# A change to a kernel

A Trainium2 kernel in raw Bass. Each change is traced through the code before it is run; then its result is given, and at the end why.

## The inputs

From the reference program:

~~~python
D_MODEL = 1024
BATCH = 1
SEQ = 256
DEPTH = 2
N_BRANCH = 4
A_HEADS = 4
A_HEAD_DIM = 128
A_WIDTH = A_HEADS * A_HEAD_DIM
IDX_HEADS = 4
IDX_DIM = 64
TOPK_MAX = 256
CB_WIDTH = 512
CB_CONV = 31
CC_WIDTH = 512
CC_CONV = 3
SB_HEADS = 4
SB_HEAD_DIM = 128
SB_WIDTH = SB_HEADS * SB_HEAD_DIM
D_FF = 2816
FFN_CONV = 3
ROPE_THETA = 500000.0
ROT_FRACTION_DIV = 4
BLOCK_Q = 128
NORM_EPS = 1e-6
SPLIT_SIZES = (A_WIDTH, A_WIDTH, A_WIDTH, IDX_HEADS * IDX_DIM, IDX_DIM, IDX_HEADS,
               2 * CB_WIDTH, 3 * CC_WIDTH, 3 * SB_WIDTH, N_BRANCH * D_MODEL)
N_IN = sum(SPLIT_SIZES)
RMS_EPS = 1e-6
Q_BLOCK = 128
MLA_HEADS = 4
MLA_NOPE = 64
MLA_ROPE = 32
MLA_V = 64
MLA_Q_LORA = 256
MLA_KV_LORA = 128
MLA_WIDTH = MLA_HEADS * MLA_V
ROPE_THETA_2 = 10000.0
GDN_HEADS = 4
GDN_DK = 128
GDN_DV = 128
GDN_CONV = 4
GDN_CHUNK = 64
GDN_WIDTH = GDN_HEADS * GDN_DV
MOBA_HEADS = 4
MOBA_DH = 64
MOBA_BLOCK = 256
MOBA_TOPK = 3
MOBA_WIDTH = MOBA_HEADS * MOBA_DH
T5_BUCKETS = 32
def setup_inputs(seed=0):
    out = dict(first_inputs(seed))
    for name, value in second_inputs(seed + 1).items():
        if name != "x":
            out[name + "_2"] = value
    return out
def setup_inputs(seed=0):
    import zlib
    import numpy as np
    out = dict(_drawn_inputs(seed))
    spreads = {}
    factors = {'g_qa': 6.894,
     'g_ka': 6.419,
     'cb_ln_b': 5.441,
     'norm_w_2': 8.0,
     'mla_q_norm_2': 8.0,
     'mla_w_uq_2': 2.901,
     'mla_kv_norm_2': 8.0,
     'gdn_norm_w_2': 8.0,
     't5_table_2': 4.911,
     'final_norm_w_2': 2.782}
    for name, (base, spread) in spreads.items():
        noise = np.random.default_rng([zlib.crc32(name.encode()), seed]).standard_normal(out[name].shape)
        drawn = base * np.exp(spread * noise) if base else spread * noise
        out[name] = __import__('jax').numpy.asarray(drawn.astype(out[name].dtype))
    for name, factor in factors.items():
        out[name] = (out[name] * factor).astype(out[name].dtype)
    return out
~~~

## The kernel

This version passes the check below. Parts that the changes do not touch are left out, as marked.

~~~python
from contextlib import ExitStack
import numpy as np
import concourse.bass as bass
from concourse import mybir
F32 = mybir.dt.float32
F32R = mybir.dt.float32r
I32 = mybir.dt.int32
ALU = mybir.AluOpType
ACT = mybir.ActivationFunctionType
AX = mybir.AxisListType
P = 128
S = 256
D = 1024
L = 2
# ... lines 15 to 17 left out
PART = 2 * 512
NPART = 4
# ... lines 20 to 49 left out
def mix0(l):
    return l * (MIX_PARTS + FFN_PARTS)
def ffn0(l):
    return mix0(l) + MIX_PARTS
def two0(l):
    return mix0(L) + l * TWO_PARTS
# ... lines 56 to 75 left out
def by_place(plan):
    out = {}
    for task, places in plan.items():
        for step, place in enumerate(places):
            out.setdefault(place, []).append((task, step))
    return out
MIX_AT, TWO_AT = by_place(MIX_PLAN), by_place(TWO_PLAN)
class Tasks:
    def __init__(self, **programs):
        self.programs = {n: (g, next(g, None)) for n, g in programs.items()}
    def run(self, steps):
        for task, step in steps:
            g, due = self.programs.get(task, (None, None))
# ... lines 89 to 94 left out
        self.sems, self.table, self.bank, self.left = sems, {}, {}, {}
        self.first = True
# ... lines 97 to 99 left out
    def up(self, name):
        self.count[name] += 1
        return self.sems[name], 1
    def now(self, name):
        return self.sems[name], self.count[name]
    def put(self, name, *key):
        self.table[key] = self.now(name)
    def at(self, *key):
        return self.table.get(key, (None, 0)) if self.first else self.table[key]
# ... lines 109 to 114 left out
SEMS = ("hi.a", "lo.v", "first.p", "second.p", "init.v",
        "norm.a", "norm.v", "norm.g", "norm.p", "mix.a", "mix.v", "ffn.a", "ffn.v", "two.a", "two.v",
        "tables.v", "tables.a", "tables.p", "conv.p", "conv.a", "conv.v", "conv.g",
        "indexer.p", "indexer.a", "indexer.v", "indexer.g", "sparse.p", "sparse.a", "sparse.v", "sparse.g",
# ... lines 119 to 125 stand in the diff
        def sb(name, shape, dt=F32):
            return ctx.enter_context(nc.sbuf_tensor(name, shape, dt))
        def sem(name):
            return ctx.enter_context(nc.semaphore("s_" + name.replace(".", "_")))
        banks = [ctx.enter_context(nc.psum_tensor(f"bank{i}", [P, 512], F32)) for i in range(8)]
        ring = sb("ring", [P, NSLOT, SLOT])
        whi = sb("whi", [P, NPART, PART], F32R)
        wlo = sb("wlo", [P, NPART, PART], F32R)
# ... lines 134 to 136 left out
        hhi = sb("hhi", [P, 8, S], F32R)
        hlo = sb("hlo", [P, 8, S], F32R)
# ... lines 139 to 143 left out
        xn = sb("xn", [P, 2, D])
        st = sb("st", [P, 512])
        sgb = sb("sgb", [P, 4, S])
        tab = sb("tab", [32, 4])
        ptb = sb("ptb", [P, 3, 4, 128])
        pt = [[ptb[:, 0], None], [ptb[:, 1], ptb[:, 2]]]
        first = ExitStack()
        fhi = first.enter_context(nc.sbuf_tensor("fhi", [P, 2, 4, S], F32R))
        flo = first.enter_context(nc.sbuf_tensor("flo", [P, 2, 4, S], F32R))
        w1 = first.enter_context(nc.sbuf_tensor("w1", [P, 18568], F32))
        first.close()
        second = ExitStack()
        second.enter_context(nc.sbuf_tensor("below", [P, 13312], F32))
# ... lines 157 to 174 left out
        def cols(h):
            return slice(h * P, h * P + P)
# ... lines 177 to 189 left out
        toepS = part1(13320, 512)[0:4]
        rt = blocks(part1(14344, 192))
        gains = part1(15368, 640)
# ... lines 193 to 198 stand in the diff
        fy, fsg = A1.rearrange("p (c s) -> p c s", c=4), B1.rearrange("p (c s) -> p c s", c=4)
        F = [(fhi[:, q], flo[:, q]) for q in range(2)]
        big = part2(0, 8192)
# ... lines 202 to 223 left out
        qc, kc, vc = (c4(big[:, o * S:(o + 4) * S]) for o in (8, 12, 16))
# ... lines 225 to 253 left out
        SEM = {n: sem(n) for n in SEMS}
        DMA = {n: sem("dma_" + n) for n in DMAS}
        s_slot = [sem(f"slot{i}") for i in range(NSLOT)]
        V = Values(SEM)
        up, now, put, at = V.up, V.now, V.put, V.at
# ... lines 259 to 261 left out
        def prm(name, layer, a0=0, a1=None):
            o, n = PL[name]
            o += layer * NPL
            return par[:, o + a0:o + (n if a1 is None else a1)]
# ... lines 266 to 272 left out
        ident = con("ident")
# ... lines 274 to 320 left out
        def part_raw(j):
            i, k0, k1, c0, c1 = parts[j]
            _, k, n = loads[i]
            return ring[:, i % NSLOT, 0:k * n].rearrange("p (k n) -> p k n", k=k)[:, k0:k1, c0:c1]
        def part_of(buf, j):
            _, k0, k1, c0, c1 = parts[j]
            return buf[:, j % NPART, 0:(k1 - k0) * (c1 - c0)].rearrange("p (k n) -> p k n", k=k1 - k0)
# ... lines 328 to 330 left out
            def take(self, e, kind, *key):
                b = self.turn[kind] % 4 + (4 if kind == "s" else 0)
                self.turn[kind] += 1
                for left in V.left.get(self.held[b], {}).values():
                    e.wait_ge(*left)
                self.held[b], V.bank[key] = key, b
                return banks[b]
        def bank(*key):
            return banks[V.bank.get(key, 0)]
        def leave(name, *key):
            V.left.setdefault(key, {})[name] = now(name)
        def tensor(e):
            ps = Banks()
            def group(o, pairs, start=True, stop=True):
                for i, (l_, r_) in enumerate(pairs):
                    done = e.matmul(o, l_, r_, start=start and i == 0, stop=stop and i == len(pairs) - 1)
                return done
            def turn(o, i_):
                n = i_.shape[0]
# ... lines 350 to 364 stand in the diff
                if mid:
                    mid()
                low_ready(j)
                for u in range(n):
                    o = held[u // 2][:, (u % 2) * S:(u % 2) * S + S]
                    for k in range(kn):
                        done = e.matmul(o, wl[:, k, cols(u)], sh[:, k0 + k, :], start=False, stop=closes,
                                        skip_group_check=True)
                done.then_inc(*up("second.p"))
            def toks(j, held, n, src, k0, opens, closes, mid=None):
                wh, wl = part_of(whi, j), part_of(wlo, j)
                sh, sl = src
                kn = wh.shape[1]
                e.wait_ge(SEM["hi.a"], j + 1)
                for u in range(2):
                    for k in range(kn):
                        for s_ in (sh, sl):
                            done = e.matmul(held[u][:, 0:n], s_[:, k0 + k, cols(u)], wh[:, k, 0:n], stop=False,
                                            start=opens and k == 0 and s_ is sh, skip_group_check=True)
                done.then_inc(*up("first.p"))
                if mid:
                    mid()
                low_ready(j)
                for u in range(2):
                    for k in range(kn):
# ... lines 390 to 406 stand in the diff
                    bk = ps.take(e, "s", tag, "lg", l, tb, hp)
                    for j in range(2):
                        h = hp + 2 * j if rowtiles else 2 * hp + j
                        done = group(bk[:, j * nk:(j + 1) * nk], [(qT(h, tb), kT(h, 0, nk))])
# ... lines 411 to 538 left out
            hh = (hhi, hlo)
            def mix_p(l):
# ... lines 541 to 544 left out
                def between(j):
                    return lambda: side.run(MIX_AT.get(2 * (j - mix0(l)), ()))
                def behind(j):
                    side.run(MIX_AT.get(2 * (j - mix0(l)) + 1, ()))
                for name, kind, n, _ in MIX_IN:
# ... lines 550 to 557 stand in the diff
                for key, _, name, q in BRANCHES:
                    for hf in range(2):
                        held = [ps.take(e, "m", name, "gate", l, hf, i) for i in range(2)]
                        for i in range(4):
                            chans(j, held, 4, hh, 2 * i, i == 0, i == 3, between(j))
# ... lines 563 to 565 left out
                        held = [ps.take(e, "m", name, l, hf, i) for i in range(2)]
                        if key == "ya":
                            e.wait_ge(*at(key, l, 0))
                            e.wait_ge(*at(key, l, 1))
                        else:
                            e.wait_ge(*at(key, l))
                        for i in range(2):
                            chans(j, held, 4, F[q], 2 * i, i == 0, i == 1, between(j))
                            behind(j)
# ... lines 575 to 586 stand in the diff
                def down(j, i6, n):
# ... lines 588 to 594 stand in the diff
                j = ffn0(l)
                for i6 in range(6):
                    n = 4 if i6 < 5 else 2
# ... lines 598 to 611 stand in the diff
                    bk = ps.take(e, "s", "bias", h)
                    e.wait_ge(DMA["bi"], 64)
                    e.wait_ge(DMA["fl"], 16)
                    group(bk[:, 0:S], [(bufB[:, 0:128], bufA[:, h * S:(h + 1) * S])]).then_inc(*up("bias.p"))
# ... lines 616 to 735 left out
            def delta_p(l):
# ... lines 737 to 795 left out
                for c in range(4):
# ... lines 797 to 814 left out
                    if c:
                        for h in range(4):
                            e.matmul(bko[:, h * 64:h * 64 + 64], Sst[h], qg[:, h, tc], start=h == 0, stop=False,
                                     skip_group_check=True)
# ... lines 819 to 827 left out
                    for h in range(4):
                        done = e.matmul(bko[:, h * 64:h * 64 + 64], Ut[rows, tb, cols(h)],
                                        AT[rows, tb, h * P + 64 * hf:h * P + 64 * hf + 64], start=c == 0, stop=True,
                                        skip_group_check=True)
# ... lines 832 to 851 left out
            def two_p(l):
# ... lines 853 to 856 left out
                def between(j):
                    return lambda: side.run(TWO_AT.get(2 * (j - two0(l)), ()))
                def behind(j):
                    side.run(TWO_AT.get(2 * (j - two0(l)) + 1, ()))
                for name, _, _ in TWO_IN:
                    if name == "ba":
                        bk = ps.take(e, "m", name, l)
                        wh, wl = part_of(whi, j), part_of(wlo, j)
# ... lines 865 to 873 left out
                        done.then_inc(*up("second.p"))
                        j += 1
                    elif name == "cvg":
                        heldv = [ps.take(e, "m", "cv", l, i) for i in range(2)]
                        heldg = ps.take(e, "m", "cg", l)
                        for i in range(4):
                            values_and_gate(j, heldv, heldg, 2 * i, i == 0, i == 3, between(j))
                            behind(j)
                            j += 1
# ... lines 883 to 894 stand in the diff
                acc = {}
# ... lines 896 to 908 stand in the diff
                for half_ in range(2):
                    w_ = (wh, wl)[half_]
                    for u in range(4):
                        for k in range(2):
                            for s_ in ((hhi, hlo) if half_ == 0 else (hhi,)):
# ... lines 914 to 930 left out
        def scalar(e):
            cut = [0]
            def split_hi(j):
# ... lines 934 to 938 left out
                if j >= NPART:
                    e.wait_ge(SEM["first.p"], j - NPART + 1)
                    e.wait_ge(*at("lo", j - NPART))
                e.activation(part_of(whi, j), part_raw(j), ACT.Copy).then_inc(*up("hi.a"))
            def split_to(j):
                while cut[0] <= j:
# ... lines 945 to 973 stand in the diff
                for h in range(4):
                    e.activation(g[:, h], g[:, h], ACT.Exp, bias=st[:, s0 + h:s0 + h + 1],
                                 accum_out=st[:, s0 + 4 + h:s0 + 5 + h]).then_inc(*up(name))
                put(name, tag, "exp", l, tb)
            def probsT_a(name, l, tag, war):
                for tb in range(2):
# ... lines 980 to 983 left out
                    e.activation(pt[tb][0].rearrange("p h k -> p (h k)"), bk[:, :], ACT.Copy).then_inc(*up(name))
# ... lines 985 to 1013 left out
            def indexer_a(l):
                yield 0
                for tb in range(2):
                    e.wait_ge(*at("ibuf", l, tb))
                    e.activation(mk[:, tb, 0:64], ibuf[:, tb, 256:320], ACT.Square,
                                 accum_out=st[:, 16 + 2 * tb:17 + 2 * tb]).then_inc(*up("indexer.a"))
# ... lines 1020 to 1057 left out
            def stick_a(l):
# ... lines 1059 to 1081 left out
                for g in range(2):
# ... lines 1083 to 1085 left out
                    e.activation(F[0][0][:, 2 * g:2 * g + 2], two(bk[:, :]), ACT.Copy).then_inc(*up("stick.a"))
                    put("stick.a", "yd", "hi", l, g)
            def short_a(l):
                yield 3
                e.wait_ge(*at("cgate", l))
# ... lines 1091 to 1097 stand in the diff
                def copies(name, dst_of, scale=None):
                    for i in range(2):
                        bk = bank(name, l, i)
# ... lines 1101 to 1104 left out
                        e.activation(dst, bk[:, 0:dst.shape[1]], ACT.Copy, **kw).then_inc(*up("mix.a"))
# ... lines 1106 to 1149 left out
                for n_b, (key, bi, name, _) in enumerate(BRANCHES):
                    for hf in range(2):
# ... lines 1152 to 1170 left out
                        if n_b == 3 and hf == 1:
                            for q in range(2):
                                if q == 0:
                                    e.wait_ge(*at(name, "gate", l, hf))
                                e.wait_ge(*at("merged", l, 3, q))
                                e.activation(hhi[:, 2 * q:2 * q + 2], mer1[:, 2 * q:2 * q + 2], ACT.Copy).then_inc(*up("mix.a"))
                                put("mix.a", "mhi", l, q)
                        for i in range(2):
                            side.run(MIX_AT.get(2 * (j - mix0(l)), ()))
                            split_to(j + 4)
                            side.run(MIX_AT.get(2 * (j - mix0(l)) + 1, ()))
                            j += 1
                for q in range(2, 4):
# ... lines 1184 to 1190 stand in the diff
                j = ffn0(l)
                for i6 in range(6):
                    n = 4 if i6 < 5 else 2
                    for i in range(4):
                        split_to(j + 4)
                        j += 1
                    for i in range(n // 2):
                        bk = bank("gate", l, i6, i)
                        if i == 0:
                            e.wait_ge(*at("gate", l, i6))
                        e.wait_ge(*(at("gtaps", l, i6 - 1, i) if i6 else at("gpad", l)))
                        e.activation(gpad[:, i, :, 2:258], two(bk[:, :]), ACT.Copy).then_inc(*up("ffn.a"))
# ... lines 1203 to 1207 left out
                    e.wait_ge(*at("gtaps", l, i6, n // 2 - 1))
                    e.activation(fsg[:, 0:n], fy[:, 0:n], ACT.Sigmoid).then_inc(*up("ffn.a"))
                    put("ffn.a", "fsig", l, i6)
                    for i in range(n // 2):
                        e.wait_ge(*at("fy", l, i6, i))
                        if i6 > 1:
                            e.wait_ge(*at("down", l, i6 - 2, 1))
                        e.activation(F[i6 % 2][0][:, 2 * i:2 * i + 2], fy[:, 2 * i:2 * i + 2], ACT.Copy).then_inc(*up("ffn.a"))
                        put("ffn.a", "f", "hi", l, i6, i)
# ... lines 1217 to 1225 stand in the diff
                    for p_ in range(2):
                        e.wait_ge(*at("taps", l, tag, p_))
                        if i and p_ == 0:
                            e.wait_ge(*at(("kc", "qc")[i - 1], l))
                        e.activation(flat(sgb[:, 2 * p_:2 * p_ + 2]), flat((kc, qc, vc)[i][:, 2 * p_:2 * p_ + 2]),
# ... lines 1231 to 1260 left out
            def latent_a(l):
                yield 0
                for tb in range(2):
                    s0 = 16 + 8 * tb
                    e.wait_ge(*at("m0", "in", l, tb))
                    e.activation(mtmp[:, tb, 0:256], m0[:, tb, 0:256], ACT.Square,
                                 accum_out=st[:, s0:s0 + 1]).then_inc(*up("latent.a"))
                    e.activation(bufC[:, 512 + 128 * tb:640 + 128 * tb], m0[:, tb, 256:384], ACT.Square,
                                 accum_out=st[:, s0 + 1:s0 + 2]).then_inc(*up("latent.a"))
# ... lines 1270 to 1273 left out
                for c in range(2):
                    e.activation(cqT[:, c], bk[:, c * S:c * S + S], ACT.Copy,
                                 scale=prm("qn2", l, c, c + 1)).then_inc(*up("latent.a"))
# ... lines 1277 to 1372 left out
            def two_a(l):
                for k, name in enumerate(("mla_w_uq_2", "mla_w_ukv_2")):
                    src = a[name][l].rearrange("(k p) n -> p k n", p=P) if k == 0 else a[name][l]
# ... lines 1376 to 1388 left out
                for n, (name, _, _) in enumerate(TWO_IN):
# ... lines 1390 to 1418 left out
                    elif name == "cqk":
                        for i, dst in enumerate((cq, ck)):
                            if i == 0:
                                e.wait_ge(*at(name, "done", l))
                            e.activation(flat(dst), bank(name, l, i)[:, :], ACT.Copy,
                                         scale=(0.125, 1.0)[i]).then_inc(*up("two.a"))
                            leave("two.a", name, l, i)
                        put("two.a", "cqk", "in", l)
                    elif name == "cvg":
                        for tb in range(2):
                            if tb == 0:
                                e.wait_ge(*at(name, "done", l))
                            e.activation(cv[:, tb], bank("cv", l, tb)[:, 0:256], ACT.Copy).then_inc(*up("two.a"))
# ... lines 1432 to 1438 left out
                if l == L - 1:
                    e.wait_ge(*at("mla", "out", "in", l, 1))
                    e.dma_start(bufA, a["final_w"]).then_inc(DMA["fn"], 16)
                e.wait_ge(*at("z", "done", l))
# ... lines 1443 to 1449 stand in the diff
                    j += 1
            e.dma_start(posi[:, :], a["pos"]).then_inc(DMA["pos"], 16)
            e.dma_start(tab[:, :], a["t5_table_2"]).then_inc(DMA["tab"], 16)
# ... lines 1453 to 1465 stand in the diff
                c = slice(512 * nh, 512 * nh + 512)
                e.wait_ge(*at("y", 0, nh))
                e.dma_start(out[0, 0:P, c], xn[:, 0, c]).then_inc(DMA["out"], 16)
        def vector(e):
            def split_lo(j):
                if j >= len(parts):
                    return
                e.wait_ge(SEM["hi.a"], j + 1)
                if j >= NPART:
                    e.wait_ge(SEM["second.p"], j - NPART + 1)
                e.tensor_tensor(part_of(wlo, j), part_raw(j), part_of(whi, j), ALU.subtract).then_inc(*up("lo.v"))
                put("lo.v", "lo", j)
            cut = [0]
            def split_to(j):
# ... lines 1480 to 1499 stand in the diff
                        e.scalar_tensor_tensor(out=hlo[:, c + j], in0=bk[:, j * S:j * S + S],
# ... lines 1501 to 1507 stand in the diff
                e.tensor_tensor(tmp[:, 0], x1, c, ALU.mult).then_inc(*up(name))
                e.tensor_tensor(tmp[:, 1], x2, s_, ALU.mult).then_inc(*up(name))
                e.tensor_tensor(tmp[:, 2], x2, c, ALU.mult).then_inc(*up(name))
                e.tensor_tensor(tmp[:, 3], x1, s_, ALU.mult).then_inc(*up(name))
                e.wait_ge(*now(name))
                e.tensor_tensor(x1, tmp[:, 0], tmp[:, 1], ALU.subtract).then_inc(*up(name))
# ... lines 1514 to 1541 left out
            def tables_v(l):
# ... lines 1543 to 1570 left out
                for which in range(2):
                    yield 1 + 2 * which
                    src = ang
# ... lines 1574 to 1775 left out
            def short_v(l):
# ... lines 1777 to 1793 left out
                e.tensor_tensor(yc, yc, gbS, ALU.mult).then_inc(*up(name))
                put(name, "cgate", l)
# ... lines 1796 to 1811 stand in the diff
                for name, _, _, _ in MIX_IN:
                    for i in range(4):
                        side.run(MIX_AT.get(2 * (j - mix0(l)), ()))
                        split_to(j + 4)
                        side.run(MIX_AT.get(2 * (j - mix0(l)) + 1, ()))
# ... lines 1817 to 1835 left out
                def low_v(q):
                    e.wait_ge(*at("mhi", l, q))
                    e.tensor_tensor(hlo[:, 2 * q:2 * q + 2], mer1[:, 2 * q:2 * q + 2], hhi[:, 2 * q:2 * q + 2],
                                    ALU.subtract).then_inc(*up("mix.v"))
                    put("mix.v", "mlo", l, q)
                for n_b, (key, bi, name, _) in enumerate(BRANCHES):
                    for hf in range(2):
# ... lines 1843 to 1855 left out
                        for i in range(2):
# ... lines 1857 to 1870 left out
                                e.tensor_tensor(m2, m2, g2, ALU.add).then_inc(*up("mix.v"))
                                put("mix.v", "merged", l, n_b, q)
# ... lines 1873 to 1884 stand in the diff
                put("ffn.v", "gpad", l)
                for i6 in range(6):
                    n = 4 if i6 < 5 else 2
                    for i in range(4):
                        split_to(j + 4)
                        j += 1
                    for i in range(n // 2):
                        last = [None] * 2
                        e.wait_ge(*at("gpad", l, i6, i))
# ... lines 1894 to 1911 left out
                    e.wait_ge(*at("up", l, i6))
                    e.wait_ge(*now("ffn.v"))
                    for i in range(n // 2):
                        y2 = fy[:, 2 * i:2 * i + 2]
                        e.tensor_tensor(y2, y2, two(bank("up", l, i6, i)[:, :]), ALU.mult).then_inc(*up("ffn.v"))
                        leave("ffn.v", "up", l, i6, i)
                        put("ffn.v", "fy", l, i6, i)
                        e.wait_ge(*at("f", "hi", l, i6, i))
                        e.tensor_tensor(F[i6 % 2][1][:, 2 * i:2 * i + 2], y2, F[i6 % 2][0][:, 2 * i:2 * i + 2],
                                        ALU.subtract).then_inc(*up("ffn.v"))
                        put("ffn.v", "f", l, i6, i)
# ... lines 1923 to 1932 stand in the diff
                    e.wait_ge(*at("bias", h))
                    e.tensor_copy(bia[:, h, :], bank("bias", h)[:, 0:S]).then_inc(*up("bias.v"))
# ... lines 1935 to 2190 left out
            def outs_v(l):
                for step, c in enumerate(OUT_ORDER):
                    yield step
                    y2 = yT[:, 2 * c:2 * c + 2]
                    if c in (1, 2):
                        hi, lo = hhi[:, 2 * c:2 * c + 2], hlo[:, 2 * c:2 * c + 2]
# ... lines 2197 to 2205 left out
            def two_v(l):
# ... lines 2207 to 2223 left out
                        four_taps(l, ("kc", "qc", "vc").index(name), 0)
# ... lines 2225 to 2229 left out
                        put("two.v", "mgs", l)
                for i in range(2):
                    if i == 0:
# ... lines 2233 to 2262 stand in the diff
                    put("norm.v", "y", tb, nh)
        def gpsimd(e):
# ... lines 2265 to 2273 stand in the diff
                root("conv.g", st[:, 14:16], st[:, 12:14], 2)
                put("conv.g", "crs", l)
            def indexer_g(l):
# ... lines 2277 to 2328 left out
            e.wait_ge(SEM["init.v"], 2)
# ... lines 2330 to 2336 left out
            norm_g("out", 0)
        def sync(e):
            def issue(i):
# ... lines 2340 to 2346 stand in the diff
            issue(1)
            issue(2)
            e.dma_start(cst[:, 128:NCN], a["consts"][:, 128:NCN]).then_inc(DMA["c"], 16)
# ... lines 2350 to 2353 left out
            for nh in range(2):
                c = slice(512 * nh, 512 * nh + 512)
                e.wait_ge(*at("y", 1, nh))
                e.dma_start(out[0, P:2 * P, c], xn[:, 1, c]).then_inc(DMA["out"], 16)
# ... lines 2358 to 2361 left out
        V.first = False
# ... lines 2363 to 2381 left out
    def put(name, m):
        o, w = CN[name]
        c[0:m.shape[0], o:o + w] = m
# ... lines 2385 to 2415 left out
    return c, oh, np.ascontiguousarray(np.eye(P, dtype=np.float32)[::-1])
def pack_params(a):
    cols = []
# ... lines 2419 to 2460 left out
~~~

## The check

Each version is built for the chip and then run in the instruction-level simulator with its race detector on. The run must end, and the outputs must be finite and agree with the reference within bounds. A version can fail by a data race, a semaphore race, a deadlock, NaN or inf, wrong values, a read of memory that it has not written, or a refusal by the build. The simulator fills memory that was never written with NaN and refuses most reads of bytes that still belong to an earlier tile.

## Change 1, to the kernel above

~~~diff
--- before.py
+++ after.py
@@ -119,7 +119,7 @@
         "stick.p", "stick.a", "stick.v", "short.a", "short.v", "bias.p", "bias.v", "taps.a", "taps.v",
         "decay.p", "decay.a", "decay.v", "latent.p", "latent.a", "latent.v", "latent.g",
         "outs.a", "outs.v", "others.p", "others.a", "others.v", "others.g", "delta.p", "delta.a", "delta.v", "delta.g")
-DMAS = ("x", "id", "c", "p", "pos", "tab", "gn", "sc", "bi", "fl", "u", "fn", "out")
+DMAS = ("x0", "x1", "id", "c", "p", "pos", "tab", "gn", "sc", "bi", "fl", "u", "fn", "out")
 def build(nc, a, out):
     ctx = ExitStack()
     with ctx:
@@ -193,6 +193,7 @@
         mer1 = c4(part1(16008, 2048))
         qk = [heads(A1, 8), heads(B1, 8)]
         vA = blocks(vAf)
+        diag = xn[:, :, 0:P]
         xnf = xn[:, :, :].rearrange("p t n -> p (t n)")
         qkT = c4(xnf)
         wk, rl = mer1[:, 4:6, :], mer1[:, 0:4, :]
@@ -350,15 +351,19 @@
                 return e.transpose(o, i_, ident[0:n, 0:n])
             def low_ready(j):
                 e.wait_ge(*at("lo", j))
-            def chans(j, held, n, src, k0, opens, closes, mid=None):
+            def chans(j, held, n, src, k0, opens, closes, mid=None, normed=None):
                 wh, wl = part_of(whi, j), part_of(wlo, j)
                 sh, sl = src
                 kn = wh.shape[1]
                 e.wait_ge(SEM["hi.a"], j + 1)
-                for u in range(n):
-                    o = held[u // 2][:, (u % 2) * S:(u % 2) * S + S]
-                    for k in range(kn):
-                        for s_ in (sh, sl):
+                if normed:
+                    e.wait_ge(*at("hhi", *normed, k0))
+                for s_ in (sh, sl):
+                    if normed and s_ is sl:
+                        e.wait_ge(*at("hlo", *normed, k0))
+                    for u in range(n):
+                        o = held[u // 2][:, (u % 2) * S:(u % 2) * S + S]
+                        for k in range(kn):
                             done = e.matmul(o, wh[:, k, cols(u)], s_[:, k0 + k, :], stop=False, skip_group_check=True,
                                             start=opens and k == 0 and s_ is sh and u % 2 == 0)
                 done.then_inc(*up("first.p"))
@@ -390,17 +395,43 @@
                         done = e.matmul(held[u][:, 0:n], sh[:, k0 + k, cols(u)], wl[:, k, 0:n], start=False, stop=closes,
                                         skip_group_check=True)
                 done.then_inc(*up("second.p"))
+            def last_pair(j, acc, src, k0, tag, l):
+                sh, sl = src
+                for tb in range(2):
+                    for nh in range(2):
+                        wh, wl = part_of(whi, j + nh), part_of(wlo, j + nh)
+                        if tb == 0:
+                            e.wait_ge(SEM["hi.a"], j + nh + 1)
+                        for k in range(2):
+                            for s_ in (sh, sl):
+                                done = e.matmul(acc[nh][tb][:, :], s_[:, k0 + k, cols(tb)], wh[:, k, :], start=False,
+                                                stop=False, skip_group_check=True)
+                        if tb == 0:
+                            low_ready(j + nh)
+                        else:
+                            done.then_inc(*up("first.p"))
+                        for k in range(2):
+                            done = e.matmul(acc[nh][tb][:, :], sh[:, k0 + k, cols(tb)], wl[:, k, :], start=False, stop=True,
+                                            skip_group_check=True)
+                        if tb == 0:
+                            done.then_inc(*up("norm.p"))
+                            put("norm.p", "acc", tag, l, tb, nh)
+                        else:
+                            done.then_inc(*up("second.p"))
+                            put("second.p", "acc", tag, l, tb, nh)
             def norm_p(name, l):
-                e.wait_ge(DMA["id"], 16)
-                for c in range(0, 8, 2):
-                    bk = ps.take(e, "m", "nT", name, l, c)
-                    for j in range(2):
-                        for tb in range(2):
-                            if j == 0:
-                                e.wait_ge(*at("xn", name, l, tb, c // 4))
-                            done = turn(bk[:, j * S + tb * P:j * S + tb * P + P], xn[:, tb, cols(c + j)])
-                    done.then_inc(*up("norm.p"))
-                    put("norm.p", "nT", name, l, c)
+                kind = "s" if (name, l) == ("two", 1) else "m"
+                bks = {}
+                for tb in range(2):
+                    e.wait_ge(*at("diag", name, l, tb))
+                    for c in range(0, 8, 2):
+                        if tb == 0:
+                            bks[c] = ps.take(e, kind, "nT", name, l, c)
+                        for j in range(2):
+                            done = group(bks[c][:, j * S + tb * P:j * S + tb * P + P],
+                                         [(x[:, tb, cols(c + j)], diag[:, tb])])
+                        done.then_inc(*up("norm.p"))
+                        put("norm.p", "nT", name, l, tb, c)
             def logits_p(name, l, tb, tag, qT, kT, rowtiles=False):
                 nk = P * (tb + 1)
                 for hp in range(2):
@@ -550,8 +581,9 @@
                     held = [ps.take(e, "m", name, l, i) for i in range(2)]
                     for i in range(4):
                         if name == "glu_b":
-                            e.wait_ge(*at("h", "mix", l, i))
-                        (chans if kind == "chans" else toks)(j, held, n, hh, 2 * i, i == 0, i == 3, between(j))
+                            chans(j, held, n, hh, 2 * i, i == 0, i == 3, between(j), ("mix", l))
+                        else:
+                            (chans if kind == "chans" else toks)(j, held, n, hh, 2 * i, i == 0, i == 3, between(j))
                         behind(j)
                         j += 1
                     put("second.p", name, l)
@@ -575,12 +607,13 @@
                             j += 1
                         put("second.p", name, l, hf)
                 acc = [ps.take(e, "s", "merge", l, i) for i in range(4)]
-                for c in range(4):
+                for c in range(3):
                     e.wait_ge(*at("mlo", l, c))
                     for nh in range(2):
-                        toks(j, [acc[nh], acc[2 + nh]], 512, hh, 2 * c, c == 0, c == 3)
+                        toks(j, [acc[nh], acc[2 + nh]], 512, hh, 2 * c, c == 0, False)
                         j += 1
-                        put("second.p", "merge", l, nh)
+                e.wait_ge(*at("mlo", l, 3))
+                last_pair(j, [[acc[nh], acc[2 + nh]] for nh in range(2)], hh, 6, "mix", l)
             def ffn_p(l):
                 norm_p("ffn", l)
                 acc = [ps.take(e, "s", "down", l, i) for i in range(4)]
@@ -588,7 +621,7 @@
                     for k in range(0, n, 2):
                         e.wait_ge(*at("f", l, i6, k // 2))
                         for nh in range(2):
-                            toks(j, [acc[nh], acc[2 + nh]], 512, F[i6 % 2], k, i6 == 0 and k == 0, i6 == 5)
+                            toks(j, [acc[nh], acc[2 + nh]], 512, F[i6 % 2], k, i6 == 0 and k == 0, False)
                             j += 1
                             put("second.p", "down", l, i6, nh)
                     return j
@@ -598,14 +631,14 @@
                     for name in ("gate", "up"):
                         held = [ps.take(e, "m", name, l, i6, i) for i in range((n + 1) // 2)]
                         for i in range(4):
-                            if i6 == 0 and name == "gate":
-                                e.wait_ge(*at("h", "ffn", l, i))
-                            chans(j, held, n, hh, 2 * i, i == 0, i == 3)
+                            chans(j, held, n, hh, 2 * i, i == 0, i == 3,
+                                  normed=("ffn", l) if i6 == 0 and name == "gate" else None)
                             j += 1
                         put("second.p", name, l, i6)
                     if i6:
                         j = down(j, i6 - 1, 4)
-                down(j, 5, 2)
+                e.wait_ge(*at("f", l, 5, 0))
+                last_pair(j, [[acc[nh], acc[2 + nh]] for nh in range(2)], F[1], 0, "ffn", l)
             def bias_p(l):
                 for h in range(4):
                     yield h
@@ -883,12 +916,11 @@
                     else:
                         held = [ps.take(e, "m", name, l, i) for i in range(1 if name == "mg" else 2)]
                         for i in range(4):
-                            if name == "kc":
-                                e.wait_ge(*at("h", "two", l, i))
                             if name == "m0":
                                 toks(j, held, 416, hh, 2 * i, i == 0, i == 3, between(j))
                             else:
-                                chans(j, held, 2 * len(held), hh, 2 * i, i == 0, i == 3, between(j))
+                                chans(j, held, 2 * len(held), hh, 2 * i, i == 0, i == 3, between(j),
+                                      ("two", l) if name == "kc" else None)
                             behind(j)
                             j += 1
                     put("second.p", name, "done", l)
@@ -896,13 +928,15 @@
                 for n, c in enumerate(OUT_ORDER):
                     e.wait_ge(*at("fin", l, c))
                     src, k0 = {0: (W0, 0), 3: (W3, 0)}.get(c, (hh, 2 * c))
+                    if n == 3:
+                        last_pair(j, acc, src, k0, "two", l)
+                        continue
                     for nh in range(2):
                         if n == 0:
                             acc[nh] = [ps.take(e, "m", "wout", l, 2 * tb + nh) for tb in range(2)]
-                        toks(j, acc[nh], 512, src, k0, n == 0, n == 3, between(j))
+                        toks(j, acc[nh], 512, src, k0, n == 0, False, between(j))
                         behind(j)
                         j += 1
-                        put("second.p", "wout", l, nh)
             def values_and_gate(j, hv, hg, k0, opens, closes, mid):
                 wh, wl = part_of(whi, j), part_of(wlo, j)
                 e.wait_ge(SEM["hi.a"], j + 1)
@@ -945,29 +979,34 @@
                     split_hi(cut[0])
                     cut[0] += 1
             def square_a(name, l, x_in):
-                for tb, nh in ((0, 0), (1, 0), (0, 1), (1, 1)):
-                    c = slice(512 * nh, 512 * nh + 512)
-                    q = 2 * tb + nh
-                    e.wait_ge(*x_in(tb, nh))
-                    e.activation(xn[:, tb, c], x[:, tb, c], ACT.Square, scale=1.0 / 32,
-                                 accum_out=st[:, q:q + 1]).then_inc(*up("norm.a"))
-                put("norm.a", "xsq", name, l)
-            def norm_a(name, l, gname, x_in):
+                for tb in range(2):
+                    for nh in range(2):
+                        c = slice(512 * nh, 512 * nh + 512)
+                        q = 2 * tb + nh
+                        e.wait_ge(*x_in(tb, nh))
+                        e.activation(xn[:, tb, c], x[:, tb, c], ACT.Square, scale=1.0 / 32,
+                                     accum_out=st[:, q:q + 1]).then_inc(*up("norm.a"))
+                    put("norm.a", "xsq", name, l, tb)
+            def norm_a(name, l, gname, x_in, j0):
                 square_a(name, l, x_in)
-                for nh in range(2):
-                    c = slice(512 * nh, 512 * nh + 512)
-                    if nh == 0:
-                        e.wait_ge(*at("xrs", name, l))
-                    e.activation(xn[:, 1, c], x[:, 1, c], ACT.Copy, scale=st[:, 7:8]).then_inc(*up("norm.a"))
-                    put("norm.a", "xn", name, l, 1, nh)
                 e.wait_ge(DMA["p"], 16)
-                for c in range(0, 8, 2):
+                bk = bank("nT", name, l, 0)
+                for tb in range(2):
+                    e.wait_ge(*at("nT", name, l, tb, 0))
+                    for j in range(2):
+                        e.activation(hhi[:, j, cols(tb)], bk[:, j * S + tb * P:j * S + tb * P + P], ACT.Copy,
+                                     scale=prm(gname, l, j, j + 1)).then_inc(*up("norm.a"))
+                        put("norm.a", "hhi0", name, l, tb, j)
+                put("norm.a", "hhi", name, l, 0)
+                split_to(j0)
+                for c in range(2, 8, 2):
                     bk = bank("nT", name, l, c)
-                    e.wait_ge(*at("nT", name, l, c))
+                    e.wait_ge(*at("nT", name, l, 1, c))
                     for j in range(2):
                         e.activation(hhi[:, c + j], bk[:, j * S:j * S + S], ACT.Copy,
                                      scale=prm(gname, l, c + j, c + j + 1)).then_inc(*up("norm.a"))
                     put("norm.a", "hhi", name, l, c)
+                    split_to(j0 + c // 2)
             def probs_a(name, l, tb, tag, lg, s0):
                 g = heads(lg[tb])[:, :, 0:P * (tb + 1)]
                 e.wait_ge(*at(tag, "max", l, tb))
@@ -1091,7 +1130,6 @@
                 e.activation(F[1][0], yc, ACT.Copy).then_inc(*up("short.a"))
                 put("short.a", "yc", "hi", l)
             def mix_a(l):
-                split_to(mix0(l) + 3)
                 j = mix0(l)
                 side = Tasks(conv=conv_a(l), indexer=indexer_a(l), sparse=sparse_a(l), stick=stick_a(l), short=short_a(l),
                              **({"tables": tables_a(l)} if l == 0 else {}))
@@ -1184,7 +1222,7 @@
                     e.wait_ge(*at("merged", l, 3, q))
                     e.activation(hhi[:, 2 * q:2 * q + 2], mer1[:, 2 * q:2 * q + 2], ACT.Copy).then_inc(*up("mix.a"))
                     put("mix.a", "mhi", l, q)
-                for i in range(8):
+                for i in range(6):
                     split_to(j + 4)
                     j += 1
             def ffn_a(l):
@@ -1217,9 +1255,6 @@
                     for i in range(4 if i6 else 0):
                         split_to(j + 4)
                         j += 1
-                for i in range(2):
-                    split_to(j + 4)
-                    j += 1
             def taps_a(l):
                 for i, tag in enumerate(("kc", "qc", "vc")):
                     yield 2 * i
@@ -1443,7 +1478,7 @@
                 e.wait_ge(*at("mgs", l))
                 for i in range(2):
                     silu_a(i, "z", l, i)
-                for i in range(8):
+                for i in range(6):
                     side.run(TWO_AT.get(2 * (j - two0(l)), ()))
                     split_to(j + 4)
                     side.run(TWO_AT.get(2 * (j - two0(l)) + 1, ()))
@@ -1453,13 +1488,14 @@
             e.dma_start(A1[0:32, 0:512], a["onehot"]).then_inc(DMA["tab"], 16)
             e.dma_start(gains, a["gains"]).then_inc(DMA["gn"], 16)
             for l in range(L):
-                norm_a("mix", l, "g_mix", lambda tb, nh: at("x", "ffn", l - 1, tb, nh) if l else (DMA["x"], 16))
+                norm_a("mix", l, "g_mix", lambda tb, nh: at("x", "ffn", l - 1, tb, nh) if l else
+                       (DMA[("x0", "x1")[tb]], 16), mix0(l))
                 mix_a(l)
-                norm_a("ffn", l, "g_ffn", lambda tb, nh: at("x", "mix", l, tb, nh))
+                norm_a("ffn", l, "g_ffn", lambda tb, nh: at("x", "mix", l, tb, nh), ffn0(l))
                 ffn_a(l)
             for l in range(L):
                 norm_a("two", l, "norm2", lambda tb, nh: at("x", "two", l - 1, tb, nh) if l else
-                       at("x", "ffn", L - 1, tb, nh))
+                       at("x", "ffn", L - 1, tb, nh), two0(l))
                 two_a(l)
             square_a("out", 0, lambda tb, nh: at("x", "two", L - 1, tb, nh))
             for nh in range(2):
@@ -1480,20 +1516,49 @@
                 while cut[0] <= j:
                     split_lo(cut[0])
                     cut[0] += 1
-            def sums_v(name, l):
-                e.wait_ge(*at("xsq", name, l))
-                e.scalar_tensor_tensor(out=st[:, 4:6], in0=st[:, 0:4:2], scalar=1e-6, in1=st[:, 1:4:2], op0=ALU.add,
-                                       op1=ALU.add).then_inc(*up("norm.v"))
-                put("norm.v", "xss", name, l)
-            def norm_v(name, l, gname):
-                sums_v(name, l)
-                for nh in range(2):
-                    c = slice(512 * nh, 512 * nh + 512)
-                    if nh == 0:
-                        e.wait_ge(*at("xrs", name, l))
-                    e.tensor_scalar(xn[:, 0, c], x[:, 0, c], st[:, 6:7], None, ALU.mult).then_inc(*up("norm.v"))
-                    put("norm.v", "xn", name, l, 0, nh)
-                for c in range(0, 8, 2):
+            def add_v(name, l, what, tag, tb, nh):
+                xs = x[:, tb, nh * 512:nh * 512 + 512]
+                key = (what, l, 2 * tb + nh)
+                e.wait_ge(*at("acc", tag, l, tb, nh))
+                e.tensor_tensor(xs, bank(*key)[:, :], xs, ALU.add).then_inc(*up(name))
+                leave(name, *key)
+                put(name, "x", tag, l, tb, nh)
+            def sums_v(name, l, tb):
+                e.wait_ge(*at("xsq", name, l, tb))
+                e.scalar_tensor_tensor(out=st[:, 4 + tb:5 + tb], in0=st[:, 2 * tb:2 * tb + 1], scalar=1e-6,
+                                       in1=st[:, 2 * tb + 1:2 * tb + 2], op0=ALU.add, op1=ALU.add).then_inc(*up("norm.v"))
+                put("norm.v", "xss", name, l, tb)
+            def ends_v(name, l, adds):
+                if adds:
+                    for tb, nh in ((0, 0), (0, 1), (1, 0)):
+                        add_v(adds[0], adds[3], adds[1], adds[2], tb, nh)
+                sums_v(name, l, 0)
+                if adds:
+                    add_v(adds[0], adds[3], adds[1], adds[2], 1, 1)
+            def norm_v(name, l, gname, adds, j0):
+                ends_v(name, l, adds)
+                def diag_v(tb):
+                    e.wait_ge(*at("xrs", name, l, tb))
+                    if (name, l, tb) == ("mix", 0, 0):
+                        e.wait_ge(DMA["id"], 16)
+                    e.tensor_scalar(diag[:, tb], ident, st[:, 6 + tb:7 + tb], None, ALU.mult).then_inc(*up("norm.v"))
+                    put("norm.v", "diag", name, l, tb)
+                def low_v(tb):
+                    bk = bank("nT", name, l, 0)
+                    for j in range(2):
+                        e.wait_ge(*at("hhi0", name, l, tb, j))
+                        e.scalar_tensor_tensor(out=hlo[:, j, cols(tb)], in0=bk[:, j * S + tb * P:j * S + tb * P + P],
+                                               scalar=prm(gname, l, j, j + 1), in1=hhi[:, j, cols(tb)], op0=ALU.mult,
+                                               op1=ALU.subtract).then_inc(*up("norm.v"))
+                diag_v(0)
+                sums_v(name, l, 1)
+                low_v(0)
+                diag_v(1)
+                low_v(1)
+                leave("norm.v", "nT", name, l, 0)
+                put("norm.v", "hlo", name, l, 0)
+                split_to(j0)
+                for c in range(2, 8, 2):
                     bk = bank("nT", name, l, c)
                     e.wait_ge(*at("hhi", name, l, c))
                     for j in range(2):
@@ -1501,7 +1566,8 @@
                                                scalar=prm(gname, l, c + j, c + j + 1), in1=hhi[:, c + j], op0=ALU.mult,
                                                op1=ALU.subtract).then_inc(*up("norm.v"))
                     leave("norm.v", "nT", name, l, c)
-                    put("norm.v", "h", name, l, c // 2)
+                    put("norm.v", "hlo", name, l, c)
+                    split_to(j0 + c // 2)
             def rope_v(name, v, nh, hd, cos, sin, tmp):
                 x1, x2 = v[:, :, 0:hd], v[:, :, hd:2 * hd]
                 c, s_ = bc(cos, [P, nh, hd]), bc(sin, [P, nh, hd])
@@ -1796,16 +1862,7 @@
                 e.wait_ge(*at("yc", "hi", l))
                 e.tensor_tensor(F[1][1], yc, F[1][0], ALU.subtract).then_inc(*up(name))
                 put(name, "yc", l)
-            def add_v(name, l, what, tag, nh):
-                e.wait_ge(*at(*what, nh))
-                for tb in range(2):
-                    xs = x[:, tb, nh * 512:nh * 512 + 512]
-                    key = (what[0], l, 2 * tb + nh)
-                    e.tensor_tensor(xs, bank(*key)[:, :], xs, ALU.add).then_inc(*up(name))
-                    leave(name, *key)
-                    put(name, "x", tag, l, tb, nh)
             def mix_v(l):
-                split_to(mix0(l) + 3)
                 j = mix0(l)
                 side = Tasks(conv=conv_v(l), indexer=indexer_v(l), sparse=sparse_v(l), stick=stick_v(l), short=short_v(l),
                              **({"tables": tables_v(l)} if l == 0 else {}))
@@ -1873,12 +1930,9 @@
                             if n_b == 3 and hf:
                                 low_v(q)
                         put("mix.v", "gated", l, 2 * n_b + hf)
-                for c in range(4):
-                    for nh in range(2):
-                        split_to(j + 4)
-                        j += 1
-                        if c == 3:
-                            add_v("mix.v", l, ("merge", l), "mix", nh)
+                for i in range(6):
+                    split_to(j + 4)
+                    j += 1
             def ffn_v(l):
                 j = ffn0(l)
                 e.memset(gpad[:, :, :, 0:2], 0.0).then_inc(*up("ffn.v"))
@@ -1923,10 +1977,6 @@
                     for i in range(4 if i6 else 0):
                         split_to(j + 4)
                         j += 1
-                for nh in range(2):
-                    split_to(j + 4)
-                    j += 1
-                    add_v("ffn.v", l, ("down", l, 5), "ffn", nh)
             def bias_v(l):
                 for h in range(4):
                     yield h
@@ -2233,30 +2283,31 @@
                         e.wait_ge(*at("M", l, 5, 1))
                     silu_v(zs[:, 2 * i:2 * i + 2], i, "z", l, i)
                 put("two.v", "zs", l)
-                for i in range(8):
+                for i in range(6):
                     side.run(TWO_AT.get(2 * (j - two0(l)), ()))
                     split_to(j + 4)
                     side.run(TWO_AT.get(2 * (j - two0(l)) + 1, ()))
                     j += 1
-                    if i > 5:
-                        add_v("two.v", l, ("wout", l), "two", i - 6)
             e.memset(onesb[:, :], 1.0).then_inc(*up("init.v"))
             e.memset(mhalf[:, :], -0.5).then_inc(*up("init.v"))
             e.memset(glup[:, :, 0:30], 0.0).then_inc(*up("init.v"))
             e.memset(ccp[:, :, 0:2], 0.0).then_inc(*up("init.v"))
             for l in range(L):
-                norm_v("mix", l, "g_mix")
+                norm_v("mix", l, "g_mix", ("ffn.v", "down", "ffn", l - 1) if l else None, mix0(l))
                 mix_v(l)
-                norm_v("ffn", l, "g_ffn")
+                norm_v("ffn", l, "g_ffn", ("mix.v", "merge", "mix", l), ffn0(l))
                 ffn_v(l)
             for l in range(L):
-                norm_v("two", l, "norm2")
+                norm_v("two", l, "norm2", ("two.v", "wout", "two", l - 1) if l else ("ffn.v", "down", "ffn", L - 1), two0(l))
                 two_v(l)
-            sums_v("out", 0)
-            e.wait_ge(*at("xrs", "out", 0))
-            e.wait_ge(DMA["fn"], 16)
-            for nh in range(2):
-                for tb in range(2):
+            ends_v("out", 0, ("two.v", "wout", "two", L - 1))
+            for tb in range(2):
+                if tb:
+                    sums_v("out", 0, 1)
+                else:
+                    e.wait_ge(DMA["fn"], 16)
+                e.wait_ge(*at("xrs", "out", 0, tb))
+                for nh in range(2):
                     c = slice(512 * nh, 512 * nh + 512)
                     e.scalar_tensor_tensor(out=xn[:, tb, c], in0=x[:, tb, c], scalar=st[:, 6 + tb:7 + tb], in1=bufA[:, c],
                                            op0=ALU.mult, op1=ALU.mult).then_inc(*up("norm.v"))
@@ -2265,9 +2316,10 @@
             def root(name, dst, src, n):
                 e.tensor_tensor(dst, src, half(n), ALU.pow).then_inc(*up(name))
             def norm_g(name, l):
-                e.wait_ge(*at("xss", name, l))
-                root("norm.g", st[:, 6:8], st[:, 4:6], 2)
-                put("norm.g", "xrs", name, l)
+                for tb in range(2):
+                    e.wait_ge(*at("xss", name, l, tb))
+                    root("norm.g", st[:, 6 + tb:7 + tb], st[:, 4 + tb:5 + tb], 1)
+                    put("norm.g", "xrs", name, l, tb)
             def conv_g(l):
                 yield 28
                 e.wait_ge(*at("cvr", l))
@@ -2340,7 +2392,8 @@
                 src, k, n = loads[i]
                 e.dma_start(ring[:, i % NSLOT, 0:k * n].rearrange("p (k n) -> p k n", k=k),
                             src).then_inc(s_slot[i % NSLOT], 16)
-            e.dma_start(x[:, :, :], a["x"][0].rearrange("(t p) d -> p t d", p=P)).then_inc(DMA["x"], 16)
+            for tb in range(2):
+                e.dma_start(x[:, tb], a["x"][0, tb * P:tb * P + P]).then_inc(DMA[("x0", "x1")[tb]], 16)
             e.dma_start(cst[:, 0:128], a["consts"][:, 0:128]).then_inc(DMA["id"], 16)
             issue(0)
             e.dma_start(par[:, :], a["params"]).then_inc(DMA["p"], 16)
~~~

### Trace

1. Hunks in order.
- `DMAS`: "x" becomes "x0", "x1".
- `diag = xn[:, :, 0:P]`: a view of columns 0 to 127 of both blocks of `xn`.
- `chans`: new `normed`; waits on "hhi" and "hlo"; `s_` is now the outer loop.
- `last_pair`: new; the last two parts ordered by tb; keys "acc" on norm.p and second.p.
- `norm_p`: transposes replaced by matmuls of `x` with `diag`; four banks; the wait on DMA["id"] is removed; kind "s" for ("two", 1).
- `mix_p`, `ffn_p`, `two_p`: "h" waits move into `chans`; final groups go to `last_pair`.
- `square_a`, `norm_a`: "xsq" per tb; `hhi` chunks 0 and 1 copied per tb; splits interleaved.
- `mix_a`, `ffn_a`, `two_a` and the vector twins: leading `split_to` removed, tails shortened.
- `add_v`, `sums_v`, `ends_v`, `norm_v`: adds move into the norm; `diag_v` and `low_v` are new.
- Final block and `norm_g`: per tb.
- `sync`: two loads of `x`.

2. `chans` flags. `start` is still true only for k = 0, `sh`, even u, once per bank. By the Trainium skill, page "PSUM — Partial Sum Buffer", that start clears the written bits of the whole bank on the quadrants written. The odd u at k = 0 then overwrites, and the `sl` pass adds. Sums are unchanged.

3. `last_pair` counts. For tb = 1 it raises first.p and second.p once per nh, two each as the two `toks` calls did. Part j's increments follow the tb = 1 matmuls, the last to read `whi` and `wlo` of part j. The Trainium skill, page "TensorE: Matmul & The Clock Gate", states that matmuls start and end in program order, so the slot release is sound. `wh[:, k, :]` is 512 wide with k = 0, 1, matching `PART`. `acc[nh][tb]` is the bank with key 2·tb+nh, as `add_v` reads it. For the ffn, `F[1]`, k0 = 0 equals `F[5 % 2]`.

4. Shortened splits. At the mix tail with first merge part J, six trips split up to J+5+4 = J+9. `last_pair` needs J+6 and J+7, both covered. J+8 is `ffn0(l)`, so j0 and j0+1 are cut already. Splitting J+9 waits for first.p ≥ J+6, given by part J+5, before `last_pair`. In the ffn, the last four trips of i6 = 5 end four parts ahead of part last−2, which covers both parts of `last_pair`. Parts j0+2, j0+3 are cut inside the norm and wait on first.p and second.p of `last_pair`, which TensorE issues before `norm_p`. No cycle forms. The dropped last two `side.run` places of the two stage are dropped on all three printed engines; the plans and the GpSimd side are left out.

5. `norm_p` arithmetic. `x[:, tb, cols]` is [128 tokens, 128 channels] as lhsT and `diag[:, tb]` is ident scaled per token, so the output is the normalised transpose. Both are fp32 in SBUF. Every matmul has start and stop and nothing accumulates; a start clears bits, not data, so the tb = 0 columns survive tb = 1. The ident load is now awaited in `diag_v`. `x` is ready: "diag" tb follows "xrs", "xss", "xsq" tb, and the squares wait on "x" tb for both nh.

6. `diag` against the squares. `square_a` writes `xn[:, tb, 0:512]` and `xn[:, tb, 512:1024]` as scratch. `diag_v(tb)` waits for "xrs" tb, downstream of "xsq" tb, so the order holds. The next norm's squares wait on `x`, downstream of TensorE work after `norm_p`. `qkT` aliases `xnf`; its writers are left out, but they consume results of matmuls issued after `norm_p`.

7. Deadlock inside the norm. VectorE runs: adds (0,0), (0,1), (1,0), sums 0, add (1,1), diag 0, sums 1, low 0, diag 1, low 1. `low_v(0)` needs "hhi0" tb 0, which needs "nT" tb 0, which needs diag 0, issued earlier. Do the bank takes block? For ("two", 1) the previous "wout" accumulators sit in "m" banks until add (1,1); kind "s" avoids them. For ("out", 0) no `norm_p` runs. For the others the "m" banks were left by earlier stages. The chain closes.

8. Bank "nT" c = 0 holds [j0 tb0 | j0 tb1 | j1 tb0 | j1 tb1], all 128 partitions. Accesses in order:
- TensorE writes tb 0 columns, then puts "nT" (0, 0).
- ScalarE reads tb 0, j = 0, puts "hhi0" (0, 0); then reads tb 0, j = 1, puts "hhi0" (0, 1).
- VectorE in `low_v(0)` waits on `at("hhi0", name, l, tb, j)` per j, then reads `bk[:, j * S + tb * P:...]`.
Does TensorE's tb 1 write collide with these reads? It waits on "diag" 1. `diag_v(1)` follows `low_v(0)` on VectorE, whose j = 1 step waited for ScalarE's second copy. Its increment comes from a later instruction of the same in-order queue, so that pair appears ordered.

9. ScalarE against VectorE in that bank. VectorE's j = 0 read waits only for "hhi0" (tb, 0). ScalarE's j = 1 copy is the next instruction on its queue, with no wait between the two copies and none on norm.v. So VectorE reads columns 0 to 127 while ScalarE may read columns 256 to 383 of the same bank and the same quadrants. The passing code avoided this: `put("norm.a", "hhi", name, l, c)` came after both copies, and VectorE waited on it, as chunks 2 to 6 still do. The PSUM page cited in step 2 states that any two different engines on one bank and quadrant raise a collision, reads against reads and disjoint columns included. Nothing orders this pair; it occurs for tb = 0 and tb = 1 of each norm, first in ("mix", 0). For tb = 1 VectorE arrives at `low_v(1)` straight after `diag_v(1)` and is already waiting, so its read starts as ScalarE begins the j = 1 copy. This is a PSUM bank conflict by the hardware rule. Whether the race detector flags two reads on disjoint columns, the Trainium skill does not say.

10. Overwriting `hhi` and `hlo`. ScalarE writes `hhi[:, 0:2, cols(0)]` after "nT" (0, 0), which follows `last_pair` on TensorE, so all earlier reads are done. `chans` waits on "hhi" k0 and "hlo" k0 with k0 = 0, 2, 4, 6, all put. The c = 0 bank's `leave` on norm.v follows `low_v(1)`, which waited for ScalarE's last read.

11. Statistics and output. `st[:, 2tb:2tb+2]`, `st[:, 4+tb]`, `st[:, 6+tb]` pass ScalarE → VectorE → GpSimd → VectorE, each with a wait. In the final block the write of `xn[:, tb, c]` follows "xrs" tb and thus the squares of that tb; the output DMAs still wait on "y". Each `x` load has its own semaphore, waited at 16.

12. Weighing. Counts, flags and waits close everywhere except step 9. There two engines read one PSUM bank without an order, in the first norm, before any other risk. The pair is read against read on disjoint bytes, so a pass remains quite possible if only byte overlaps with a write are reported. On the printed lines and the stated bank rule, the forecast is a data race through a PSUM bank conflict.

Verdict before the run: it fails with a data race (chance of passing: 45 in 100).

### Result

The version failed with a data race.

~~~text
PsumBankConflict: PSUM bank conflict (core 0): DVE READ(bank0) and the earlier Activation READ(bank0) both use PSUM bank 0, partitions 0-31, and nothing orders them: the earlier instruction is Activation instruction #10 and engine DVE is only synchronized with Activation instructions through #9.
Prior Instruction I-11370 : ACT Activation out=[dt.float32r@hhi_set+256:[[2048, 128], [1, 128]]] in=[dt.float32@bank0_set+256:[[512, 128], [1, 128]], 0, dt.float32@par_set+1:[[660, 128], [1, 1]], 0] func=ActivationFunctionType.Copy  update:S[s_norm_a]++1
Current Instruction I-13943 : DVE TensorScalarPtr wait:S[s_norm_a]>=5 out=[dt.float32r@hlo_set:[[2048, 128], [1, 128]]] in=[dt.float32@bank0_set:[[512, 128], [1, 128]], dt.float32@par_set:[[660, 128], [1, 1]], dt.float32r@hhi_set:[[2048, 128], [1, 128]]] op0=AluOpType.mult reverse0=False op1=AluOpType.subtract reverse1=False apply_transpose=False is_tensor_scalar_addr=False is_scalar_tensor_tensor=True is_tensor_tensor_scan=False negate_second_output=False  update:S[s_norm_v]++1
~~~

## Trying a fix

Step 9 found this: Activation instruction #10, the copy at bank0+256, is unordered with the DVE read of bank0, whose wait s_norm_a>=5 reaches only instruction #9. `low_v` must wait until both copies of its tb have finished, so "hhi0" belongs after the pair.

~~~diff
--- before.py
+++ after.py
@@ -997,5 +997,5 @@
                         e.activation(hhi[:, j, cols(tb)], bk[:, j * S + tb * P:j * S + tb * P + P], ACT.Copy,
                                      scale=prm(gname, l, j, j + 1)).then_inc(*up("norm.a"))
-                        put("norm.a", "hhi0", name, l, tb, j)
+                    put("norm.a", "hhi0", name, l, tb)
                 put("norm.a", "hhi", name, l, 0)
                 split_to(j0)
@@ -1546,6 +1546,6 @@
                 def low_v(tb):
                     bk = bank("nT", name, l, 0)
+                    e.wait_ge(*at("hhi0", name, l, tb))
                     for j in range(2):
-                        e.wait_ge(*at("hhi0", name, l, tb, j))
                         e.scalar_tensor_tensor(out=hlo[:, j, cols(tb)], in0=bk[:, j * S + tb * P:j * S + tb * P + P],
                                                scalar=prm(gname, l, j, j + 1), in1=hhi[:, j, cols(tb)], op0=ALU.mult,
~~~

Each `low_v` now starts after both ScalarE copies of its tb. ScalarE's next reads of the bank need "nT" 1, hence "diag" 1, whose count on norm.v includes both operations of `low_v(0)`; the same chain holds back TensorE. The added wait needs only copies that do not depend on the `low_v` that waits for them, so no cycle forms. The main risk is a later fault that the first norm hid, in `last_pair`, the shortened splits or left-out users of `xn`. Chance of passing: 84 in 100.

The patched version passed the check.

The pass confirms that the named pair was the fault, and shows none of the feared later ones in `last_pair`, the shortened splits or the users of `xn`; the patched version was not run on a chip. The patch cures the fault. It gives up only the overlap of VectorE's j = 0 subtraction with ScalarE's j = 1 copy, which the bank does not allow. The two edits were tested together, and no other printed place needs mending.

## Why change 1 failed

The rule is in the Trainium skill, page "PSUM — Partial Sum Buffer": two engines on one bank and quadrant collide, reads against reads and disjoint columns included. The kernel before the change also read these banks from both engines, but its "hhi" was put after both copies. By that page a chip is harmed too when the reads overlap in time: the run ends with status 1004 and colliding reads mostly return wrong data (not run).

The trace in hindsight. Step 9 decided it and named the reported pair, first in ("mix", 0). Step 4 miscounts the dropped `side.run` places: two parts with two places each make four. Step 1's "leading `split_to` removed" holds in the printed diff only for `mix_a` and `mix_v`. The result settles the doubt of steps 9 and 12: two reads on disjoint columns of one bank are reported. Step 8's order of TensorE's tb 1 write after `low_v(0)` was not reached by the failing run; the patched version keeps that order and passed. Step 4 (plans, ffn trip count), step 5 (dtype of `x`), step 6 (`qkT` writers) and step 7 ("left by earlier stages") rested on left-out lines, and the patched version, which keeps those parts of the change, passed.

To carry over. When a change moves a `put` or wait to a finer grain around a PSUM bank that two engines access, check that each pair of their accesses to the same bank and quadrant is ordered one way or the other, whatever the columns and even when both only read.
